# A change to a kernel

A Trainium2 kernel in Tile for eight cores. Each change is traced through the code before it is run; then its result is given, and at the end why.

## The reference

~~~python
import jax, jax.numpy as jnp
from jax import lax
import numpy as np
D_MODEL = 1024
BATCH = 1
SEQ = 1024
DEPTH = 1
D_FF = 2816
POOL_WIDTH = D_MODEL // 2
POOL_WINDOWS = (2, 4, 8, 16)
N_POOL_GROUPS = len(POOL_WINDOWS)
POOL_GROUP = POOL_WIDTH // N_POOL_GROUPS
N_SB_HEADS = 8
SB_HEAD_DIM = 64
SB_WIDTH = N_SB_HEADS * SB_HEAD_DIM
Q_BLOCK = 128
IN_WIDTH = POOL_WIDTH + 3 * SB_WIDTH + 2 * D_MODEL
RMS_EPS = 1e-6
kernel_name = "macaron_pool_stickbreaking_gated_hybrid"
def rmsnorm(x, g):
    xf = x.astype(jnp.float32)
    r = lax.rsqrt(jnp.mean(xf * xf, axis=-1, keepdims=True) + RMS_EPS)
    return (xf * r * g.astype(jnp.float32)).astype(x.dtype)
def swiglu(x, w_gate_up, w_down):
    gu = x @ w_gate_up
    g, u = jnp.split(gu, 2, axis=-1)
    return (jax.nn.silu(g) * u) @ w_down
def causal_pool_mixer(xp, w_group, pool_scale):
    b, s, _ = xp.shape
    xg = xp.reshape(b, s, N_POOL_GROUPS, POOL_GROUP)
    pos = jnp.arange(s, dtype=jnp.int32)
    outs = []
    for gi, w in enumerate(POOL_WINDOWS):
        xi = xg[:, :, gi, :].astype(jnp.float32)
        cs = jnp.cumsum(xi, axis=1)
        lower = jnp.concatenate([jnp.zeros((b, w, POOL_GROUP), cs.dtype), cs[:, : s - w]], axis=1)
        count = jnp.minimum(pos + 1, w).astype(jnp.float32)[None, :, None]
        mean = (cs - lower) / count
        outs.append((mean - xi).astype(xp.dtype))
    y = jnp.stack(outs, axis=2)
    y = jnp.einsum('bsgc,gcd->bsgd', y, w_group)
    return y.reshape(b, s, POOL_WIDTH) * pool_scale
def stick_breaking_attention(q, k, v):
    s_len = q.shape[2]
    scale = 1.0 / np.sqrt(SB_HEAD_DIM)
    outs = []
    for blk in range(s_len // Q_BLOCK):
        i0, i1 = blk * Q_BLOCK, (blk + 1) * Q_BLOCK
        qb = q[:, :, i0:i1]
        kb = k[:, :, :i1]
        vb = v[:, :, :i1]
        z = jnp.einsum('bhqd,bhkd->bhqk', qb, kb).astype(jnp.float32) * scale
        qpos = jnp.arange(i0, i1)[:, None]
        kpos = jnp.arange(i1)[None, :]
        mask = kpos < qpos
        log_beta = jax.nn.log_sigmoid(z)
        log_1m_beta = jnp.where(mask, jax.nn.log_sigmoid(-z), 0.0)
        log_a = log_beta + lax.cumsum(log_1m_beta, axis=3, reverse=True) - log_1m_beta
        a = jnp.where(mask, jnp.exp(log_a), 0.0)
        outs.append(jnp.einsum('bhqk,bhkd->bhqd', a.astype(vb.dtype), vb))
    return jnp.concatenate(outs, axis=2)
def gated_mixer_block(u, w_in, pool_w_group, pool_scale, w_branch_pool, w_branch_attn, w_out):
    b, s, _ = u.shape
    proj = u @ w_in
    o1 = POOL_WIDTH
    o2 = o1 + SB_WIDTH
    o3 = o2 + SB_WIDTH
    o4 = o3 + SB_WIDTH
    xp = proj[..., :o1]
    q = proj[..., o1:o2].reshape(b, s, N_SB_HEADS, SB_HEAD_DIM).transpose(0, 2, 1, 3)
    k = proj[..., o2:o3].reshape(b, s, N_SB_HEADS, SB_HEAD_DIM).transpose(0, 2, 1, 3)
    v = proj[..., o3:o4].reshape(b, s, N_SB_HEADS, SB_HEAD_DIM).transpose(0, 2, 1, 3)
    gate_logits = proj[..., o4:]
    y_pool = causal_pool_mixer(xp, pool_w_group, pool_scale) @ w_branch_pool
    o_sb = stick_breaking_attention(q, k, v).transpose(0, 2, 1, 3).reshape(b, s, SB_WIDTH)
    y_sb = o_sb @ w_branch_attn
    g = jax.nn.sigmoid(gate_logits.astype(jnp.float32)).astype(u.dtype)
    g_pool, g_sb = jnp.split(g, 2, axis=-1)
    return (g_pool * y_pool + g_sb * y_sb) @ w_out
def setup_float32(seed: int = 0) -> dict:
    key = jax.random.key(0)
    ks = jax.random.split(key, 20)
    f32 = jnp.float32
    def w(k, shape, fan_in):
        return jax.random.normal(k, shape, f32) * (fan_in ** -0.5)
    def gain(k, shape):
        return 1.0 + 0.05 * jax.random.normal(k, shape, f32)
    L = DEPTH
    return {
        "x": jax.random.normal(ks[0], (BATCH, SEQ, D_MODEL), f32),
        "ffn1_norm": gain(ks[1], (L, D_MODEL)),
        "ffn1_w_gate_up": w(ks[2], (L, D_MODEL, 2 * D_FF), D_MODEL),
        "ffn1_w_down": w(ks[3], (L, D_FF, D_MODEL), D_FF),
        "mix_norm": gain(ks[4], (L, D_MODEL)),
        "w_in": w(ks[5], (L, D_MODEL, IN_WIDTH), D_MODEL),
        "pool_w_group": w(ks[6], (L, N_POOL_GROUPS, POOL_GROUP, POOL_GROUP), POOL_GROUP),
        "pool_scale": gain(ks[7], (L, POOL_WIDTH)),
        "w_branch_pool": w(ks[8], (L, POOL_WIDTH, D_MODEL), POOL_WIDTH),
        "w_branch_attn": w(ks[9], (L, SB_WIDTH, D_MODEL), SB_WIDTH),
        "w_out": w(ks[10], (L, D_MODEL, D_MODEL), D_MODEL),
        "ffn2_norm": gain(ks[11], (L, D_MODEL)),
        "ffn2_w_gate_up": w(ks[12], (L, D_MODEL, 2 * D_FF), D_MODEL),
        "ffn2_w_down": w(ks[13], (L, D_FF, D_MODEL), D_FF),
        "final_norm": gain(ks[14], (D_MODEL,)),
    }
def reference_float32(x, ffn1_norm, ffn1_w_gate_up, ffn1_w_down, mix_norm, w_in, pool_w_group,
              pool_scale, w_branch_pool, w_branch_attn, w_out, ffn2_norm, ffn2_w_gate_up,
              ffn2_w_down, final_norm):
    h = x
    for l in range(DEPTH):
        h = h + 0.5 * swiglu(rmsnorm(h, ffn1_norm[l]), ffn1_w_gate_up[l], ffn1_w_down[l])
        u = rmsnorm(h, mix_norm[l])
        h = h + gated_mixer_block(u, w_in[l], pool_w_group[l], pool_scale[l],
                                  w_branch_pool[l], w_branch_attn[l], w_out[l])
        h = h + 0.5 * swiglu(rmsnorm(h, ffn2_norm[l]), ffn2_w_gate_up[l], ffn2_w_down[l])
    return rmsnorm(h, final_norm)
_drawn_inputs = setup_float32
def setup_float32(seed=0):
    import zlib
    import numpy as np
    out = dict(_drawn_inputs(seed))
    spreads = {}
    factors = {'pool_scale': 2.817, 'ffn2_norm': 3.247}
    for name, (base, spread) in spreads.items():
        noise = np.random.default_rng([zlib.crc32(name.encode()), seed]).standard_normal(out[name].shape)
        drawn = base * np.exp(spread * noise) if base else spread * noise
        out[name] = __import__('jax').numpy.asarray(drawn.astype(out[name].dtype))
    for name, factor in factors.items():
        out[name] = (out[name] * factor).astype(out[name].dtype)
    return out
def setup_inputs():
    return {k: jnp.asarray(v).astype(jnp.bfloat16) for k, v in setup_float32(0).items()}
def reference(**inputs):
    out = reference_float32(**{k: v.astype(jnp.float32) for k, v in inputs.items()})
    return jax.tree.map(lambda v: v.astype(jnp.bfloat16), out)
~~~

## The kernel

This version passes the check below.

~~~python
import contextlib
import ml_dtypes
import numpy as np
import concourse.bass as bass
from concourse import mybir
from concourse.libnrt import PhysicalAddress, get_dma_mask_from_physical, logical_to_physical_core_id
BF = mybir.dt.bfloat16
F32 = mybir.dt.float32
ACT = mybir.ActivationFunctionType
ALU = mybir.AluOpType
P = 128
EPS = 1e-6
FF = 1408
CH = [(0, 512), (512, 512), (1024, 384)]
WINDOWS = (2, 4, 8, 16)
def input_shard_spec():
    return {
        "x": (None, ("core_a", "core_b"), None),
        "ffn1_w_down": (None, "hbm", None),
        "ffn2_w_down": (None, "hbm", None),
    }
def _consts():
    i = np.arange(P)
    ident = np.eye(P, dtype=np.float32)
    negt = -(i[:, None] >= i[None, :]).astype(np.float32)
    negone = -np.ones((P, P), np.float32)
    strict = (i[:, None] < i[None, :])
    mask01 = strict.astype(np.float32)
    maskadd = np.where(strict, 0.0, -1e30).astype(np.float32)
    sq = np.concatenate([ident, negt, negone, mask01, maskadd], axis=1)
    band = np.zeros((8, P, 4, P), np.float32)
    halo = np.zeros((8, 16, 4, P), np.float32)
    for r in range(8):
        for g, w in enumerate(WINDOWS):
            for s in range(P):
                pos = r * P + s
                cnt = min(pos + 1, w)
                for d in range(w):
                    if pos - d < 0:
                        break
                    if s - d >= 0:
                        band[r, s - d, g, s] += 1.0 / cnt
                    else:
                        halo[r, 16 + s - d, g, s] += 1.0 / cnt
                band[r, s, g, s] -= 1.0
    bf = ml_dtypes.bfloat16
    return sq.astype(bf), band.reshape(8, P, 512).astype(bf), halo.reshape(8, 16, 512).astype(bf)
def _peer(arm, rank):
    me = arm.logical % 8
    node = arm.node_id_4
    src = logical_to_physical_core_id(arm.logical, node)
    dst = logical_to_physical_core_id(arm.logical - me + rank, node)
    pa = PhysicalAddress.from_phys(dst)
    return pa, get_dma_mask_from_physical(src, dst)
def _fan(arm, per=2):
    me = arm.logical % 8
    taken, out = 0, {}
    order = sorted(range(8), key=lambda r: bin(_peer(arm, r)[1]).count("1"))
    for r in order:
        pa, mask = _peer(arm, r)
        free = mask & ~taken
        es = [e for e in range(16) if free >> e & 1][:per]
        assert len(es) == per
        m = sum(1 << e for e in es)
        taken |= m
        out[r] = (pa, m)
    return out
def kernel(tc, ins, outs):
    nc = tc.nc
    E = mybir.EngineType
    sq_np, band_np, halo_np = _consts()
    sq_d = nc.inline_tensor(sq_np, name="csq")
    band_d = nc.inline_tensor(band_np, name="cband")
    halo_d = nc.inline_tensor(halo_np, name="chalo")
    out = outs[0]
    ORDERED = {E.PE, E.SP, E.Pool, E.Activation}
    es = contextlib.ExitStack()
    with es:
        cp = es.enter_context(tc.sbuf_pool(name="cp", bufs=1))
        wp = es.enter_context(tc.sbuf_pool(name="wp", bufs=12))
        rp = es.enter_context(tc.sbuf_pool(name="rp", bufs=8))
        sb = es.enter_context(tc.sbuf_pool(name="sb", bufs=2))
        ps = es.enter_context(tc.psum_pool(name="ps", bufs=2))
        def mm_tile(name):
            return ps.tile([P, 512], F32, name=name, tag="mm", bufs=4)
        def tr_tile(name):
            return ps.tile([P, 8, P], BF, name=name, tag="tr", bufs=2)
        def acc_tile(name):
            return ps.tile([P, 512], F32, name=name, tag="acc", bufs=2)
        rx1 = cp.tile([P, 1024], BF, name="rx1")
        qkr = cp.tile([P, 8, 256], BF, name="qkr")
        vr = cp.tile([P, 8, P], BF, name="vr")
        hal = cp.tile([P, 512], BF, name="hal")
        otr = cp.tile([P, 4, P], BF, name="otr")
        u2 = cp.tile([P, 2, 8, P], BF, name="u2")
        r2p = cp.tile([P, 1], F32, name="r2p")
        rxe = cp.tile([P, 1024], BF, name="rxe")
        rxl = cp.tile([P, 1024], BF, name="rxl")
        every = cp.tile([P, 7, 1024], BF, name="every")
        jt = nc.tensor.partition_id() % 2
        csq = cp.tile([P, 5, P], BF, name="csq_s")
        ident, negt, negone, mask01, maskadd = (csq[:, k, :] for k in range(5))
        sq_v = sq_d[:, :].rearrange("p (a b) -> p a b", a=5)
        xs = [rp.tile([P, 1024], BF, name=f"xs{t}", tag="t2") for t in range(2)]
        grow = cp.tile([28, P], BF, name="grow")
        nc.sync.dma_start(out=xs[0][:], in_=ins["x"][0, 0:P, :])
        nc.scalar.dma_start(out=grow[0:8, :], in_=ins["ffn1_norm"][0].rearrange("(a p) -> a p", p=P))
        nc.sync.dma_start(out=csq[:, 0:1, :], in_=sq_v[:, 0:1, :])
        nc.scalar.dma_start(out=xs[1][:], in_=ins["x"][0, P:2 * P, :])
        pid = nc.sync.partition_id()
        j = pid % 2
        neghalf = cp.tile([P, 2], F32, name="neghalf")
        nc.gpsimd.memset(neghalf[:], -0.5)
        warm = cp.tile([P, 1], F32, name="warm")
        nc.scalar.activation(warm[:], neghalf[:, 0:1], ACT.Silu)
        zeros = rp.tile([P, 512], BF, name="zeros", tag="t2")
        nc.gpsimd.memset(zeros[:], 0.0)
        nc.vector.memset(hal[:], 0.0)
        nc.vector.memset(qkr[64:P, :, :], 0.0)
        nc.vector.memset(vr[:, :, 64:P], 0.0)
        halo = cp.tile([P, 4, P], BF, name="halo")
        nc.vector.memset(halo[:], 0.0)
        S_RX1, S_QK, S_V, S_HAL, S_OT, S_U2, S_R2, S_E, S_L, S_OUT = 0, 1, 2, 3, 4, 5, 6, 7, 9, 12
        cc = es.enter_context(tc.collective(
            replica_groups=[list(range(8))],
            shared_outs=[t[:] for t in (rx1, qkr, vr, hal, otr, u2, r2p, rxe, rxl, every)],
            sems=S_OUT + 7,
        ))
        order = contextlib.ExitStack()
        order.enter_context(tc.manual_schedule(engines=ORDERED))
        def after(dma, *sources):
            for s in sources:
                tc.add_manual_dep(dma.ins, s.ins.name, mybir.DependencyInfo(
                    mybir.DependencyClass.Sync, mybir.DependencyReason.DATA), reason="load behind an exchange")
        def load_gu(n, c, which, pieces=1):
            o, w = CH[c]
            t = wp.tile([P, 8, w], BF, name=f"w{which}{c}_{n}", tag="w")
            col = j * FF + (2 * FF if which == "u" else 0) + o
            src = ins[f"ffn{n}_w_gate_up"][0, :, bass.ds(col, w)].rearrange("(k p) n -> p k n", p=P)
            s = 8 // pieces
            d = [nc.sync.dma_start(out=t[:, a * s:a * s + s, :], in_=src[:, a * s:a * s + s, :]) for a in range(pieces)]
            return t, d[0]
        def load_rows(name, ap, a, b):
            t = wp.tile([P, b - a, 1024], BF, name=name, tag="w")
            d = nc.sync.dma_start(out=t[:], in_=ap.rearrange("(k p) n -> p k n", p=P)[:, a:b, :])
            return t, d
        def load_in(nm, o):
            t = wp.tile([P, 8, 512], BF, name=f"win_{nm}", tag="w")
            d = nc.sync.dma_start(out=t[:], in_=ins["w_in"][0].rearrange("(k p) n -> p k n", p=P)[:, :, o:o + 512])
            return t, d
        DN = ((0, 4), (4, 8), (8, 11))
        wgu, wd = {1: [], 2: []}, {1: [], 2: []}
        wgu[1].append((load_gu(1, 0, "g", 4)[0], load_gu(1, 0, "u", 4)[0]))
        wgu[1].append((load_gu(1, 1, "g", 2)[0], load_gu(1, 1, "u", 2)[0]))
        for a, nm in ((1, "mix_norm"), (2, "ffn2_norm")):
            nc.sync.dma_start(out=grow[8 * a:8 * a + 8, :], in_=ins[nm][0].rearrange("(a p) -> a p", p=P))
        nc.sync.dma_start(out=grow[24:28, :], in_=ins["pool_scale"][0].rearrange("(a p) -> a p", p=P))
        wgu[1].append((load_gu(1, 2, "g")[0], load_gu(1, 2, "u")[0]))
        for a, b in DN:
            wd[1].append(load_rows(f"wd{a}_1", ins["ffn1_w_down"][0], a, b)[0])
        win = {}
        xo = cp.tile([P, 1024], BF, name="xo")
        nc.sync.dma_start(out=xo[:], in_=ins["x"][0, bass.ds(j * P, P), :])
        win["k"] = load_in("k", 1024)[0]
        win["q"] = load_in("q", 512)[0]
        mark = cp.tile([P, 16], F32, name="mark")
        marks = []
        def send(fn, engines=(E.Pool,)):
            for arm in tc.SwitchCoreId(list(engines), n=256):
                fn(arm)
            if E.SP not in engines:
                n = len(marks)
                marks.append(nc.gpsimd.memset(mark[:, n:n + 1], 0.0))
                return marks[-1]
        def to_pair(arm, dst, src, sem, one=False):
            pa, mask = _peer(arm, (arm.logical % 8) ^ 1)
            cc.remote_dma(dst, src, remote_sem=cc.sems[sem], pid=pa.pnc, routing_id=pa.rid, dma_engine_mask=1 if one else mask)
        gT = cp.tile([P, 28], F32, name="gT")
        id32 = cp.tile([P, P], F32, name="id32")
        nc.vector.tensor_copy(id32[:], ident)
        class Rms:
            def __init__(self, name):
                self.ss = sb.tile([P, 4], F32, name="ss")
                self.name, self.n, self.ms = name, 0, None
            def add(self, hb, lo, hi):
                junk = sb.tile([P, 512], BF, name="junk", bufs=1)
                nc.scalar.activation(junk[:, 0:hi - lo], hb[:, lo:hi], ACT.Square, scale=1.0 / 32.0, accum_out=self.ss[:, self.n:self.n + 1])
                self.n += 1
            def sum(self):
                for i in range(self.n):
                    ms = sb.tile([P, 1], F32, name="ms", bufs=4)
                    if i == 0:
                        nc.vector.tensor_scalar(ms[:], self.ss[:, 0:1], EPS, None, op0=ALU.add)
                    else:
                        nc.vector.tensor_tensor(ms[:], self.ms[:], self.ss[:, i:i + 1], op=ALU.add)
                    self.ms = ms
                return self.ms
            def done(self):
                if self.ms is None:
                    self.sum()
                r = cp.tile([P, 1], F32, name=self.name)
                nc.gpsimd.tensor_tensor(r[:], self.ms[:], neghalf[:, 0:1], op=ALU.pow)
                return r
        def spread(r, out):
            a = acc_tile("rb")
            nc.tensor.matmul(a[:, 0:P], lhsT=r[:, 0:1].to_broadcast([P, P]), rhs=id32[:], start=True, stop=True)
            nc.scalar.copy(out, a[:, 0:P])
        class Flip:
            def __init__(self, hb, g0, uT, bank=tr_tile):
                self.hb, self.g0, self.uT, self.bank = hb, g0, uT, bank
                self.tp = {}
            def pe(self, *groups):
                for ks in groups:
                    tp = self.bank("tp")
                    for i, k in enumerate(ks):
                        nc.tensor.transpose(tp[:, i, :], self.hb[:, k * P:(k + 1) * P], ident)
                        self.tp[k] = (tp, i)
            def act(self, ks):
                for k in ks:
                    tp, i = self.tp[k]
                    nc.scalar.activation(self.uT[:, k, :], tp[:, i, :], ACT.Copy, scale=gT[:, self.g0 + k:self.g0 + k + 1])
            def dve(self, ks):
                tp, i = self.tp[ks[0]]
                a, n = ks[0], len(ks)
                g = gT[:, self.g0 + a:self.g0 + a + n].unsqueeze(2).to_broadcast([P, n, P])
                nc.vector.tensor_tensor(self.uT[:, a:a + n, :], tp[:, i:i + n, :], g, op=ALU.mult)
        class Ffn:
            def __init__(self, n, uT, rb):
                self.n, self.uT, self.rb = n, uT, rb
                self.hT = sb.tile([P, 11, 2, P], BF, name="hT", tag="wide", bufs=1)
            def bank(self):
                return mm_tile("gu")
            def mm(self, bank, which, c, b, ks, ts=slice(0, 2), joint=False):
                w = wgu[self.n][c][which]
                out = bank[:].rearrange("p (w t n) -> p w t n", w=2, t=2)[:, which, ts, :]
                for k in ks:
                    nc.tensor.matmul(out, lhsT=w[:, k, b * P:(b + 1) * P], rhs=self.uT[:, ts, k, :],
                                     start=k == 0 and not (joint and which), stop=k == 7 and not (joint and not which), skip_group_check=joint)
            def finish(self, bank, c, b, ts=slice(0, 2)):
                n = ts.stop - ts.start
                t = sb.tile([P, 2, 2, P], F32, name="gut")
                v = bank[:].rearrange("p (w t n) -> p w t n", w=2, t=2)
                for w in range(2) if n == 2 else (slice(0, 2),):
                    if n == 2:
                        nc.vector.tensor_tensor(t[:, w, :, :], v[:, w, :, :], self.rb[:], op=ALU.mult)
                    else:
                        i = ts.start
                        nc.vector.tensor_tensor(t[:, :, i, :], v[:, :, i, :], self.rb[:, i, :].unsqueeze(1).to_broadcast([P, 2, P]), op=ALU.mult)
                s = sb.tile([P, 2, P], BF, name="silu")
                nc.scalar.activation(s[:, ts, :], t[:, 0, ts, :], ACT.Silu)
                nc.vector.tensor_tensor(self.hT[:, CH[c][0] // P + b, ts, :], s[:, ts, :], t[:, 1, ts, :], op=ALU.mult)
            def gates(self, c):
                n = CH[c][1] // P
                banks = [self.bank() for _ in range(n)]
                for k in range(8):
                    for b in range(n):
                        self.mm(banks[b], 0, c, b, (k,))
                return banks
            def ups(self, c, banks):
                for b, bank in enumerate(banks):
                    self.mm(bank, 1, c, b, range(8))
                    self.finish(bank, c, b)
            def chunk(self, c, ahead=1):
                n = CH[c][1] // P
                banks = {}
                for b in range(n):
                    for g in range(b, max(ahead, b + 1)):
                        if g not in banks:
                            banks[g] = self.bank()
                            self.mm(banks[g], 0, c, g, range(8))
                    self.mm(banks[b], 1, c, b, range(8))
                    self.finish(banks[b], c, b)
            def down(self, slot, acc, lo, hi, ks):
                for k in ks:
                    if isinstance(slot, int):
                        w = self.hT[:, k, slot, :]
                    else:
                        w = self.hT[:, k, bass.ds(slot, 1), :].rearrange("p o n -> p (o n)")
                    nc.tensor.matmul(acc, lhsT=w, rhs=wd[self.n][k // 4][:, k % 4, lo:hi], start=k == 0, stop=k == 10)
            def partial(self, slot, rx, sem, resid):
                acc = [acc_tile("dacc") for _ in range(2)]
                tx = rp.tile([P, 1024], BF, name=f"tx{self.n}", tag="t2")
                self.down(slot, acc[0][:], 0, 512, range(11))
                nc.scalar.copy(tx[:, 0:512], acc[0][:])
                self.down(slot, acc[1][:], 512, 1024, range(11))
                nc.vector.tensor_copy(tx[:, 512:1024], acc[1][:])
                sent = send(lambda arm: to_pair(arm, rx[:], tx[:], sem))
                cc.wait_inc(cc.sems[sem], 16, acquire=[rx[:]])
                t = sb.tile([P, 1024], F32, name="resid", tag="mid", bufs=1)
                for n in range(2):
                    s = slice(n * 512, n * 512 + 512)
                    nc.vector.scalar_tensor_tensor(t[:, s], rx[:, s], 0.5, resid[:, s], op0=ALU.mult, op1=ALU.add)
                return t, sent
        def half_add(h, acc, t, lo, hi):
            nc.vector.scalar_tensor_tensor(h[:, lo:hi], acc, 0.5, t[:, lo:hi], op0=ALU.mult, op1=ALU.add)
        xT = sb.tile([P, 2, 8, P], BF, name="xT", tag="mid", bufs=1)
        fx = [Flip(xs[0], 0, xT[:, 0]),
              Flip(xs[1], 0, xT[:, 1], lambda name: ps.tile([P, 8, P], BF, name=name, tag="acc", bufs=2))]
        busy = mm_tile("busy")
        def warm_up(n):
            for _ in range(n):
                nc.tensor.matmul(busy[:], lhsT=zeros[:, 0:P], rhs=zeros[:], start=True, stop=True)
        warm_up(5)
        F1 = Ffn(1, xT, None)
        fx[0].pe(range(0, 5))
        gps = acc_tile("gps")
        nc.tensor.matmul(gps[:, 0:8], lhsT=grow[0:8, :], rhs=ident[0:8, 0:8], start=True, stop=True)
        nc.vector.tensor_copy(gT[:, 0:8], gps[:, 0:8])
        fx[0].pe(range(5, 8))
        fx[0].dve((0, 1))
        fx[0].dve((2, 3, 4))
        fx[0].act(range(5, 8))
        fx[1].pe(range(0, 5), range(5, 8))
        fx[1].dve((0, 1))
        fx[1].dve((2, 3, 4))
        fx[1].act(range(5, 8))
        b0 = F1.gates(0)
        rb1 = cp.tile([P, 2, P], F32, name="rb1")
        rq = [Rms("r1a"), Rms("r1b")]
        for t in range(2):
            rq[t].add(xs[t], 0, 512)
            rq[t].add(xs[t], 512, 1024)
        rq = [q.done() for q in rq]
        for t in range(2):
            spread(rq[t], rb1[:, t, :])
        F1.rb = rb1
        F1.ups(0, b0)
        F1.chunk(1, 3)
        gps = acc_tile("gps")
        nc.tensor.matmul(gps[:, 0:28], lhsT=grow[:], rhs=ident[0:28, 0:28], start=True, stop=True)
        nc.vector.tensor_copy(gT[:, 8:28], gps[:, 8:28])
        F1.chunk(2)
        t1, sent = F1.partial(1 - jt, rx1, S_RX1, xo)
        win["x"], d = load_in("x", 0)
        after(d, sent)
        win["v"] = load_in("v", 1536)[0]
        win["g0"] = load_in("g0", 2048)[0]
        h1 = cp.tile([P, 1024], BF, name="h1")
        ao = [acc_tile("dacc") for _ in range(2)]
        F1.down(jt, ao[0][:], 0, 512, range(11))
        half_add(h1, ao[0][:], t1, 0, 512)
        uT = rp.tile([P, 8, P], BF, name="uT", tag="t2")
        f1 = Flip(h1, 8, uT)
        rm = Rms("rmix")
        F1.down(jt, ao[1][:], 512, 1024, range(8))
        f1.pe((0, 1), (2, 3))
        f1.dve((0, 1))
        f1.act((2, 3))
        rm.add(h1, 0, 512)
        F1.down(jt, ao[1][:], 512, 1024, range(8, 11))
        def turned(bank, nm, b, ks):
            for k in ks:
                nc.tensor.matmul(bank[:, b * P:(b + 1) * P], lhsT=win[nm][:, k, b * P:(b + 1) * P], rhs=uT[:, k, :],
                                 start=k == 0 and b == 0, stop=k == 7 and b == 3, skip_group_check=True)
        def turned4(bank, nm, ks):
            for b in range(4):
                turned(bank, nm, b, ks)
        def quad(bank):
            return bank[:].rearrange("p (b n) -> p b n", b=4)
        kp, qp = mm_tile("p_k"), mm_tile("p_q")
        turned4(kp, "k", range(4))
        half_add(h1, ao[1][:, 0:256], t1, 512, 768)
        rm.add(h1, 512, 768)
        half_add(h1, ao[1][:, 256:512], t1, 768, 1024)
        rm.add(h1, 768, 1024)
        f1.pe((4, 5), (6, 7))
        r1 = rm.done()
        f1.dve((4, 5))
        f1.act((6, 7))
        turned4(qp, "q", range(4))
        turned4(kp, "k", range(4, 8))
        R1 = cp.tile([P, P], F32, name="R1")
        spread(r1, R1[:])
        R1b = R1[:].unsqueeze(1).to_broadcast([P, 4, P])
        qks = rp.tile([P, 4, 2, P], BF, name="qks", tag="t2")
        nc.vector.tensor_tensor(qks[:, :, 1, :], quad(kp), R1b, op=ALU.mult)
        turned4(qp, "q", range(4, 8))
        nc.vector.scalar_tensor_tensor(qks[:, :, 0, :], quad(qp), 0.125, R1b, op0=ALU.mult, op1=ALU.mult)
        def fan_out(arm, src, dst, sem):
            tr = []
            for h, (pa, m) in _fan(arm).items():
                tr.append(bass.RemoteDMATransfer(
                    dma_engine_mask=m, srcs=[src(h)],
                    dsts=[bass.Dst(dst, rid=pa.rid, pnc=pa.pnc, write_sem=cc.sems[sem].sem)], alu_op=0))
            cc.remote_dma_fused(tr)
        qk_sent = send(lambda arm: fan_out(
            arm, lambda h: qks[(h % 2) * 64:(h % 2) * 64 + 64, h // 2, :, :], qkr[0:64, arm.logical % 8, :], S_QK))
        win["g1"], d = load_in("g1", 2560)
        after(d, qk_sent)
        nc.sync.dma_start(out=csq[:, 1:5, :], in_=sq_v[:, 1:5, :])
        band = cp.tile([P, 4, P], BF, name="band")
        nc.sync.dma_start(out=band[:], in_=band_d[bass.ds(pid, 1), :, :].rearrange("o p (g s) -> (o p) g s", g=4))
        nc.sync.dma_start(out=halo[0:16, :, :], in_=halo_d[bass.ds(pid, 1), :, :].rearrange("o p (g s) -> (o p) g s", g=4))
        wgr = cp.tile([P, 4, P], BF, name="wgr")
        nc.sync.dma_start(out=wgr[:], in_=ins["pool_w_group"][0].rearrange("g c d -> c g d"))
        def rows(nm):
            a = mm_tile(f"p_{nm}")
            for k in range(8):
                nc.tensor.matmul(a[:], lhsT=uT[:, k, :], rhs=win[nm][:, k, :], start=k == 0, stop=k == 7)
            return a
        xpp = rows("x")
        xrow = cp.tile([P, 512], BF, name="xrow")
        nc.vector.tensor_scalar(xrow[:], xpp[:], r1[:, 0:1], None, op0=ALU.mult)
        vp = rows("v")
        vrow = cp.tile([P, 512], BF, name="vrow")
        nc.vector.tensor_scalar(vrow[:], vp[:], r1[:, 0:1], None, op0=ALU.mult)
        def halo_v(arm):
            pa, mask = _peer(arm, (arm.logical + 1) % 8)
            m = sum(1 << e for e in [e for e in range(16) if mask >> e & 1][:4])
            cc.remote_dma(hal[0:16, :], xrow[112:128, :], remote_sem=cc.sems[S_HAL], pid=pa.pnc, routing_id=pa.rid, dma_engine_mask=m)
            fan_out(arm, lambda h: vrow[:, h * 64:(h + 1) * 64], vr[:, arm.logical % 8, 0:64], S_V)
        v_sent = send(halo_v)
        cc.wait_inc(cc.sems[S_QK], 16, acquire=[qkr[:]])
        cc.wait_inc(cc.sems[S_HAL], 4, acquire=[hal[:]])
        cc.wait_inc(cc.sems[S_V], 16, acquire=[vr[:]])
        wbp, d = load_rows("wbp", ins["w_branch_pool"][0], 0, 4)
        after(d, v_sent)
        win["g2"] = load_in("g2", 3072)[0]
        win["g3"] = load_in("g3", 3584)[0]
        wba, _ = load_rows("wba", ins["w_branch_attn"][0], 0, 4)
        wo = [load_rows("wo0", ins["w_out"][0], 0, 4)[0]]
        th = cp.tile([P, 16, P], BF, name="th")
        glr = {}
        def keep(gi, a):
            glr[gi] = sb.tile([P, 4, P], F32, name="glr", bufs=3)
            nc.vector.tensor_tensor(glr[gi][:], quad(a), R1b, op=ALU.mult)
        def logits(gi):
            a = mm_tile("gl")
            turned4(a, f"g{gi}", range(8))
            keep(gi, a)
        def gate(gi):
            nc.scalar.activation(th[:, 4 * gi:4 * gi + 4, :], glr[gi][:], ACT.Tanh, scale=0.5)
        sp_all = sb.tile([P, 36, P], BF, name="sp", tag="wide", bufs=1)
        ssum_all = sb.tile([P, 28, P], BF, name="ssum", tag="mid", bufs=1)
        sp, ssum = [], []
        for jj in range(8):
            o = jj * (17 - jj) // 2
            sp.append(sp_all[:, o:o + 8 - jj, :])
            o -= jj
            ssum.append(ssum_all[:, o:o + 7 - jj, :])
        def first_pass(jj, between=lambda: None):
            for lo, hi in ((4, 8), (0, 4)):
                a0 = max(lo, jj)
                if a0 >= hi:
                    continue
                n = hi - a0
                z = mm_tile("z")
                nc.tensor.matmul(z[:, :n * P], lhsT=qkr[:, jj, P:2 * P], rhs=qkr[:, a0:hi, 0:P], start=True, stop=True)
                nc.scalar.activation(sp[jj][:, a0 - jj:hi - jj, :], z[:, :n * P].rearrange("p (a b) -> p a b", b=P), ACT.Softplus)
                between()
            nc.vector.tensor_tensor(sp[jj][:, 0, :], sp[jj][:, 0, :], mask01, op=ALU.mult)
            if jj > 0:
                if jj < 7:
                    nc.vector.tensor_tensor(ssum[jj - 1][:, 1:, :], sp[jj][:, 1:, :], ssum[jj][:], op=ALU.add)
                nc.vector.tensor_copy(ssum[jj - 1][:, 0, :], sp[jj][:, 0, :])
        mpT = rp.tile([P, 8, P], BF, name="mpT", tag="t2")
        def branch(a, w, src, n):
            for b in range(4):
                c = (4 * n + b) * P
                for k in range(4):
                    nc.tensor.matmul(a[:, b * P:(b + 1) * P], lhsT=w[:, k, c:c + P], rhs=src[:, k, :], start=k == 0, stop=k == 3)
        yb = {}
        def pool_out(n):
            yb[n] = acc_tile("yb")
            branch(yb[n], wbp, y2T, n)
        def pool_gated(n):
            s = slice(4 * n, 4 * n + 4)
            nc.vector.scalar_tensor_tensor(mpT[:, s, :], th[:, s, :], 1.0, quad(yb[n]), op0=ALU.add, op1=ALU.mult)
        gl0 = acc_tile("gl0")
        pieces = [(b, range(k, k + 4)) for b in range(4) for k in (0, 4)]
        def piece():
            if pieces:
                turned(gl0, "g0", *pieces.pop(0))
        for jj in (7, 6, 5, 4):
            first_pass(jj)
        for jj in (3, 2, 1, 0):
            first_pass(jj, piece)
        keep(0, gl0)
        yp = acc_tile("yp")
        for g in range(4):
            cs = slice(g * P, (g + 1) * P)
            nc.tensor.matmul(yp[:, cs], lhsT=xrow[:, cs], rhs=band[:, g, :], start=True, stop=False)
            nc.tensor.matmul(yp[:, cs], lhsT=hal[:, cs], rhs=halo[:, g, :], start=False, stop=True)
        ypT = cp.tile([P, 512], BF, name="ypT")
        nc.vector.tensor_copy(ypT[:], yp[:])
        logits(1)
        y2 = acc_tile("y2")
        for g in range(4):
            cs = slice(g * P, (g + 1) * P)
            nc.tensor.matmul(y2[:, cs], lhsT=wgr[:, g, :], rhs=ypT[:, cs], start=True, stop=True)
        y2T = cp.tile([P, 4, P], BF, name="y2T")
        nc.vector.tensor_tensor(y2T[:], quad(y2), gT[:, 24:28].unsqueeze(2).to_broadcast([P, 4, P]), op=ALU.mult)
        oS = rp.tile([64, 1024], BF, name="oS", tag="t2")
        oacc = {4: acc_tile("oacc"), 0: acc_tile("oacc")}
        units = [(4, jj) for jj in (4, 5, 6, 7, 3, 2, 1, 0)] + [(0, jj) for jj in (0, 1, 2, 3)]
        late = []
        def values(lo, jj, at, n):
            hi = lo + 4
            first, last = (4, 0) if lo else (0, 3)
            nc.tensor.matmul(oacc[lo][:, (4 - n) * P:512], lhsT=vr[:, jj, :], rhs=at[:, :n * P], start=jj == first, stop=jj == last, skip_group_check=True)
            if jj == last:
                (nc.vector.tensor_copy if lo else nc.scalar.copy)(oS[:, lo * P:lo * P + 512], oacc[lo][0:64, :])
        for lo, jj in units:
            hi = lo + 4
            a0 = max(lo, jj)
            n = hi - a0
            L = mm_tile("L")
            nc.tensor.matmul(L[:, :n * P], lhsT=qkr[:, jj, P:2 * P], rhs=qkr[:, a0:hi, 0:P], start=True, stop=False)
            if a0 == jj:
                nc.tensor.matmul(L[:, 0:P], lhsT=ident, rhs=maskadd, start=False, stop=False)
            s0 = max(a0, jj + 1)
            if s0 < hi:
                nc.tensor.matmul(L[:, (s0 - a0) * P:n * P], lhsT=negone, rhs=ssum[jj][:, s0 - jj - 1:hi - jj - 1, :], start=False, stop=False)
            nc.tensor.matmul(L[:, :n * P], lhsT=negt, rhs=sp[jj][:, a0 - jj:hi - jj, :], start=False, stop=True)
            at = sb.tile([P, 512], BF, name="at", bufs=5)
            nc.scalar.activation(at[:, :n * P], L[:, :n * P], ACT.Exp)
            late.append((lo, jj, at, n))
            if len(late) > 3:
                values(*late.pop(0))
        while late:
            values(*late.pop(0))
        back_sent = send(lambda arm: fan_out(
            arm, lambda h: oS[:, h * P:(h + 1) * P], otr[(arm.logical % 2) * 64:(arm.logical % 2) * 64 + 64, arm.logical % 8 // 2, :], S_OT))
        cc.wait_inc(cc.sems[S_OT], 16, acquire=[otr[:]])
        t, d = load_rows("wo1", ins["w_out"][0], 4, 8)
        after(d, back_sent)
        wo.append(t)
        wgu[2].append((load_gu(2, 0, "g")[0], load_gu(2, 0, "u")[0]))
        g1_2 = load_gu(2, 1, "g")[0]
        gfin = cp.tile([P, 1024], BF, name="gfin")
        gate(0)
        gate(1)
        logits(2)
        pool_out(0)
        pool_gated(0)
        pool_out(1)
        pool_gated(1)
        gate(2)
        mT = rp.tile([P, 8, P], BF, name="mT", tag="t2")
        def merge(n):
            a = mm_tile("ya")
            branch(a, wba, otr, n)
            s = slice(4 * n, 4 * n + 4)
            ms_ = sb.tile([P, 4, P], BF, name="ms_")
            nc.vector.scalar_tensor_tensor(ms_[:], th[:, 8 + 4 * n:12 + 4 * n, :], 1.0, quad(a), op0=ALU.add, op1=ALU.mult)
            nc.vector.tensor_tensor(mT[:, s, :], mpT[:, s, :], ms_[:], op=ALU.add)
        def out_part(n, ks):
            for k in ks:
                nc.tensor.matmul(oa[n][:], lhsT=mT[:, k, :], rhs=wo[k // 4][:, k % 4, n * 512:(n + 1) * 512], start=k == 0, stop=k == 7)
        merge(0)
        logits(3)
        gate(3)
        merge(1)
        oa = [acc_tile("oa") for _ in range(2)]
        out_part(0, range(4))
        out_part(1, range(4))
        h2 = cp.tile([P, 1024], BF, name="h2")
        f2 = Flip(h2, 16, u2[:, 1])
        r2m = Rms("r2o")
        def half2(lo, hi):
            half_add(h2, oa[lo // 512][:, lo % 512:(hi - 1) % 512 + 1], h1, lo, hi)
        out_part(0, range(4, 8))
        half2(0, 256)
        half2(256, 512)
        out_part(1, range(4, 6))
        f2.pe((0, 1))
        f2.act((0, 1))
        out_part(1, (6,))
        f2.pe((2, 3))
        f2.dve((2, 3))
        out_part(1, (7,))
        r2m.add(h2, 0, 512)
        half2(512, 768)
        r2m.add(h2, 512, 768)
        half2(768, 1024)
        r2m.add(h2, 768, 1024)
        r2 = r2m.done()
        rb2 = cp.tile([P, 2, P], F32, name="rb2")
        F2 = Ffn(2, u2, rb2)
        own, peer = slice(1, 2), slice(0, 1)
        b0 = [F2.bank() for _ in range(4)]
        for b in range(4):
            F2.mm(b0[b], 0, 0, b, range(4), own, joint=True)
        f2.pe((4, 5), (6, 7))
        f2.dve((4, 5))
        f2.act((6, 7))
        for b in range(4):
            F2.mm(b0[b], 1, 0, b, range(4), own, joint=True)
        for b in range(4):
            F2.mm(b0[b], 0, 0, b, range(4, 8), own, joint=True)
        spread(r2, rb2[:, 1, :])
        for b in range(4):
            F2.mm(b0[b], 1, 0, b, range(4, 8), own, joint=True)
        def u2_send(arm):
            to_pair(arm, u2[:, 0], u2[:, 1], S_U2)
            to_pair(arm, r2p[:], r2[:], S_R2, one=True)
        u2_sent = send(u2_send)
        cc.wait_inc(cc.sems[S_U2], 16, acquire=[u2[:, 0]])
        cc.wait_inc(cc.sems[S_R2], 1, acquire=[r2p[:]])
        t, d = load_gu(2, 1, "u")
        after(d, u2_sent)
        wgu[2].append((g1_2, t))
        wgu[2].append((load_gu(2, 2, "g")[0], load_gu(2, 2, "u")[0]))
        for a, b in DN:
            wd[2].append(load_rows(f"wd{a}_2", ins["ffn2_w_down"][0], a, b)[0])
        nc.sync.dma_start(out=gfin[:], in_=ins["final_norm"].rearrange("(o n) -> o n", o=1).to_broadcast([P, 1024]))
        for b in range(4):
            F2.finish(b0[b], 0, b, own)
            F2.mm(b0[b], 0, 0, b, range(8), peer)
            F2.mm(b0[b], 1, 0, b, range(8), peer)
            if b == 0:
                spread(r2p, rb2[:, 0, :])
        for b in range(4):
            F2.finish(b0[b], 0, b, peer)
        F2.chunk(1)
        F2.chunk(2)
        order.close()
        order.enter_context(tc.manual_schedule(engines=ORDERED | {E.DVE}))
        parts = wp.tile([P, 2, 1024], F32, name="parts", tag="w")
        bfs = [wp.tile([P, 4, 1024], BF, name=f"bfs{i}", tag="w") for i in range(2)]
        class Last:
            def __init__(self, i, slot, ranges, rx, sem):
                self.slot, self.ranges, self.rx, self.sem = slot, ranges, rx, sem
                self.s = parts[:, i, :]
                self.tx, self.h3, self.hg, self.fin = (bfs[i][:, k, :] for k in range(4))
                self.acc = []
                self.rf = Rms(f"r3_{i}")
            def part(self, i, tile):
                lo, hi = self.ranges[i]
                a = tile(f"dacc{i}")[:, 0:hi - lo]
                F2.down(self.slot, a, lo, hi, range(11))
                nc.scalar.copy(self.tx[:, lo:hi], a)
                self.acc.append(a)
            def swap(self, i):
                lo, hi = self.ranges[i]
                send(lambda arm: to_pair(arm, self.rx[:, lo:hi], self.tx[:, lo:hi], self.sem + i))
                cc.wait_inc(cc.sems[self.sem + i], 16, acquire=[self.rx[:, lo:hi]])
            def own(self, i):
                lo, hi = self.ranges[i]
                half_add(self.s, self.acc[i], h2, lo, hi)
            def total(self, i):
                lo, hi = self.ranges[i]
                nc.vector.scalar_tensor_tensor(self.h3[:, lo:hi], self.rx[:, lo:hi], 0.5, self.s[:, lo:hi], op0=ALU.mult, op1=ALU.add)
            def square(self, i):
                self.rf.add(self.h3, *self.ranges[i])
            def gain(self, i):
                lo, hi = self.ranges[i]
                nc.vector.tensor_tensor(self.hg[:, lo:hi], self.h3[:, lo:hi], gfin[:, lo:hi], op=ALU.mult)
            def scale(self, r):
                nc.vector.tensor_scalar(self.fin, self.hg, r[:, 0:1], None, op0=ALU.mult)
        te = Last(0, jt, ((0, 512), (512, 1024)), rxe, S_E)
        tl = Last(1, 1 - jt, ((0, 512), (512, 832), (832, 1024)), rxl, S_L)
        def gather(rest, t):
            def run(arm):
                me = arm.logical % 8
                if me:
                    if me in rest:
                        pa, mask = _peer(arm, 0)
                        cc.remote_dma(every[:, me - 1, :], t.fin, remote_sem=cc.sems[S_OUT + me - 1], pid=pa.pnc, routing_id=pa.rid, dma_engine_mask=mask)
                    return
                rows = out[0].rearrange("(r p) n -> r p n", p=P)
                for r in rest:
                    if r == 0:
                        nc.sync.dma_start(out=rows[0], in_=t.fin)
                        continue
                    n = bin(get_dma_mask_from_physical(
                        logical_to_physical_core_id(arm.logical + r, arm.node_id_4),
                        logical_to_physical_core_id(arm.logical, arm.node_id_4))).count("1")
                    cc.wait_inc(cc.sems[S_OUT + r - 1], n, acquire=[every[:, r - 1, :]])
                    nc.sync.dma_start(out=rows[r], in_=every[:, r - 1, :])
            send(run, engines=(E.Pool, E.SP))
        for i in range(2):
            te.part(i, acc_tile)
            te.swap(i)
            te.own(i)
        tl.part(0, acc_tile)
        for i in range(2):
            te.total(i)
            te.square(i)
        for i in range(2):
            te.gain(i)
        re_ = te.rf.done()
        tl.swap(0)
        tl.own(0)
        te.scale(re_)
        gather((1, 3, 5, 7), te)
        tl.part(1, acc_tile)
        tl.swap(1)
        tl.own(1)
        tl.total(0)
        tl.square(0)
        tl.gain(0)
        tl.part(2, mm_tile)
        tl.swap(2)
        tl.total(1)
        tl.square(1)
        tl.gain(1)
        tl.rf.sum()
        tl.own(2)
        tl.total(2)
        lo, hi = tl.ranges[2]
        ms = sb.tile([P, 1], F32, name="msf")
        junk2 = sb.tile([P, 192], BF, name="junk2", tag="junk", bufs=1)
        nc.vector.tensor_tensor_reduce(out=junk2[:], in0=tl.h3[:, lo:hi], in1=tl.h3[:, lo:hi], scale=1.0 / 1024.0, scalar=tl.rf.ms[:, 0:1],
                                       op0=ALU.mult, op1=ALU.add, accum_out=ms[:])
        tl.rf.ms = ms
        rl = tl.rf.done()
        tl.gain(2)
        tl.scale(rl)
        gather((0, 2, 4, 6), tl)
        order.close()
~~~

## The check

Each version is built for the chip and then run in the instruction-level simulator with its race detector on. The run must end, and the outputs must be finite and agree with the reference within bounds. A version can fail by a data race, a semaphore race, a deadlock, NaN or inf, wrong values, a read of memory that it has not written, or a refusal by the build. The simulator fills memory that was never written with NaN and refuses most reads of bytes that still belong to an earlier tile. Tile gives a tile its slot at its first write; tiles of one tag take their slots in the order in which the code first writes them, while other ready work may be reordered; a deadlock over slots is found when the kernel is built. The race detector takes semaphore waits and drains, with what follows from them, as order. Queue order serves between TensorE's matmuls and transposes, except in the row-tile case below; on another engine it does not order a compute instruction's write after an earlier compute instruction's read, whatever the distance. It also counts as data races, when nothing orders them, two engines on one PSUM bank and 32-partition quadrant, reads included; two matmuls from different row tiles of one tiling mode into one bank and quadrant; and two Pool instructions in which different Q7 cores both read or both write the same 16 partitions, the cores being counted from each operand's start partition. A wait on an engine's compute instruction covers its earlier compute instructions. Most reads of SBUF or PSUM bytes last written under another tensor's name are refused, padding included.

## Change 1, to the kernel above

~~~diff
--- before.py
+++ after.py
@@ -96,7 +96,7 @@
         r2p = cp.tile([P, 1], F32, name="r2p")
         rxe = cp.tile([P, 1024], BF, name="rxe")
         rxl = cp.tile([P, 1024], BF, name="rxl")
-        every = cp.tile([P, 7, 1024], BF, name="every")
+        every = cp.tile([P, 7, 1026], BF, name="every")
         jt = nc.tensor.partition_id() % 2
         csq = cp.tile([P, 5, P], BF, name="csq_s")
         ident, negt, negone, mask01, maskadd = (csq[:, k, :] for k in range(5))
@@ -120,11 +120,11 @@
         nc.vector.memset(vr[:, :, 64:P], 0.0)
         halo = cp.tile([P, 4, P], BF, name="halo")
         nc.vector.memset(halo[:], 0.0)
-        S_RX1, S_QK, S_V, S_HAL, S_OT, S_U2, S_R2, S_E, S_L, S_OUT = 0, 1, 2, 3, 4, 5, 6, 7, 9, 12
+        S_RX1, S_QK, S_V, S_HAL, S_OT, S_U2, S_R2, S_E, S_L, S_OUT, S_DONE, S_AHEAD = 0, 1, 2, 3, 4, 5, 6, 7, 9, 12, 19, 24
         cc = es.enter_context(tc.collective(
             replica_groups=[list(range(8))],
             shared_outs=[t[:] for t in (rx1, qkr, vr, hal, otr, u2, r2p, rxe, rxl, every)],
-            sems=S_OUT + 7,
+            sems=S_AHEAD + 1,
         ))
         order = contextlib.ExitStack()
         order.enter_context(tc.manual_schedule(engines=ORDERED))
@@ -165,16 +165,17 @@
         win["q"] = load_in("q", 512)[0]
         mark = cp.tile([P, 16], F32, name="mark")
         marks = []
-        def send(fn, engines=(E.Pool,)):
+        def send(fn, engines=(E.Pool,), marked=True):
             for arm in tc.SwitchCoreId(list(engines), n=256):
                 fn(arm)
-            if E.SP not in engines:
+            if E.SP not in engines and marked:
                 n = len(marks)
                 marks.append(nc.gpsimd.memset(mark[:, n:n + 1], 0.0))
                 return marks[-1]
-        def to_pair(arm, dst, src, sem, one=False):
+        def to_pair(arm, dst, src, sem, one=False, done=None):
             pa, mask = _peer(arm, (arm.logical % 8) ^ 1)
-            cc.remote_dma(dst, src, remote_sem=cc.sems[sem], pid=pa.pnc, routing_id=pa.rid, dma_engine_mask=1 if one else mask)
+            cc.remote_dma(dst, src, remote_sem=cc.sems[sem], local_sem=None if done is None else cc.sems[done],
+                          pid=pa.pnc, routing_id=pa.rid, dma_engine_mask=1 if one else mask)
         gT = cp.tile([P, 28], F32, name="gT")
         id32 = cp.tile([P, P], F32, name="id32")
         nc.vector.tensor_copy(id32[:], ident)
@@ -195,10 +196,11 @@
                         nc.vector.tensor_tensor(ms[:], self.ms[:], self.ss[:, i:i + 1], op=ALU.add)
                     self.ms = ms
                 return self.ms
-            def done(self):
+            def done(self, r=None):
                 if self.ms is None:
                     self.sum()
-                r = cp.tile([P, 1], F32, name=self.name)
+                if r is None:
+                    r = cp.tile([P, 1], F32, name=self.name)
                 nc.gpsimd.tensor_tensor(r[:], self.ms[:], neghalf[:, 0:1], op=ALU.pow)
                 return r
         def spread(r, out):
@@ -617,23 +619,27 @@
         order.close()
         order.enter_context(tc.manual_schedule(engines=ORDERED | {E.DVE}))
         parts = wp.tile([P, 2, 1024], F32, name="parts", tag="w")
-        bfs = [wp.tile([P, 4, 1024], BF, name=f"bfs{i}", tag="w") for i in range(2)]
+        bfs = [wp.tile([P, 4096], BF, name=f"bfs{i}", tag="w") for i in range(2)]
         class Last:
-            def __init__(self, i, slot, ranges, rx, sem):
-                self.slot, self.ranges, self.rx, self.sem = slot, ranges, rx, sem
+            def __init__(self, i, slot, ranges, rx, sem, done):
+                self.slot, self.ranges, self.rx, self.sem, self.sent = slot, ranges, rx, sem, done
                 self.s = parts[:, i, :]
-                self.tx, self.h3, self.hg, self.fin = (bfs[i][:, k, :] for k in range(4))
+                self.tx, self.h3, self.hg = bfs[i][:, 0:1024], bfs[i][:, 1024:2048], bfs[i][:, 2048:3074]
+                self.fin = self.h3
+                self.r = self.hg[:, 1024:1026].bitcast(F32)
                 self.acc = []
                 self.rf = Rms(f"r3_{i}")
-            def part(self, i, tile):
+            def mm(self, i, tile):
                 lo, hi = self.ranges[i]
                 a = tile(f"dacc{i}")[:, 0:hi - lo]
                 F2.down(self.slot, a, lo, hi, range(11))
-                nc.scalar.copy(self.tx[:, lo:hi], a)
                 self.acc.append(a)
+            def copy(self, i):
+                lo, hi = self.ranges[i]
+                nc.scalar.copy(self.tx[:, lo:hi], self.acc[i])
             def swap(self, i):
                 lo, hi = self.ranges[i]
-                send(lambda arm: to_pair(arm, self.rx[:, lo:hi], self.tx[:, lo:hi], self.sem + i))
+                send(lambda arm: to_pair(arm, self.rx[:, lo:hi], self.tx[:, lo:hi], self.sem + i, done=self.sent + i), marked=False)
                 cc.wait_inc(cc.sems[self.sem + i], 16, acquire=[self.rx[:, lo:hi]])
             def own(self, i):
                 lo, hi = self.ranges[i]
@@ -646,57 +652,82 @@
             def gain(self, i):
                 lo, hi = self.ranges[i]
                 nc.vector.tensor_tensor(self.hg[:, lo:hi], self.h3[:, lo:hi], gfin[:, lo:hi], op=ALU.mult)
-            def scale(self, r):
-                nc.vector.tensor_scalar(self.fin, self.hg, r[:, 0:1], None, op0=ALU.mult)
-        te = Last(0, jt, ((0, 512), (512, 1024)), rxe, S_E)
-        tl = Last(1, 1 - jt, ((0, 512), (512, 832), (832, 1024)), rxl, S_L)
-        def gather(rest, t):
-            def run(arm):
-                me = arm.logical % 8
-                if me:
-                    if me in rest:
-                        pa, mask = _peer(arm, 0)
-                        cc.remote_dma(every[:, me - 1, :], t.fin, remote_sem=cc.sems[S_OUT + me - 1], pid=pa.pnc, routing_id=pa.rid, dma_engine_mask=mask)
-                    return
-                rows = out[0].rearrange("(r p) n -> r p n", p=P)
-                for r in rest:
-                    if r == 0:
-                        nc.sync.dma_start(out=rows[0], in_=t.fin)
-                        continue
-                    n = bin(get_dma_mask_from_physical(
-                        logical_to_physical_core_id(arm.logical + r, arm.node_id_4),
-                        logical_to_physical_core_id(arm.logical, arm.node_id_4))).count("1")
-                    cc.wait_inc(cc.sems[S_OUT + r - 1], n, acquire=[every[:, r - 1, :]])
-                    nc.sync.dma_start(out=rows[r], in_=every[:, r - 1, :])
-            send(run, engines=(E.Pool, E.SP))
-        for i in range(2):
-            te.part(i, acc_tile)
-            te.swap(i)
-            te.own(i)
-        tl.part(0, acc_tile)
-        for i in range(2):
-            te.total(i)
-            te.square(i)
-        for i in range(2):
-            te.gain(i)
-        re_ = te.rf.done()
+            def scale(self):
+                nc.vector.tensor_scalar(self.fin, self.hg[:, 0:1024], self.r, None, op0=ALU.mult)
+        te = Last(0, jt, ((0, 512), (512, 1024)), rxe, S_E, S_DONE)
+        tl = Last(1, 1 - jt, ((0, 512), (512, 832), (832, 1024)), rxl, S_L, S_DONE + 2)
+        rows = out[0].rearrange("(r p) n -> r p n", p=P)
+        AHEAD = 832
+        def engines_to_first(arm, rank):
+            return bin(get_dma_mask_from_physical(
+                logical_to_physical_core_id(arm.logical - arm.logical % 8 + rank, arm.node_id_4),
+                logical_to_physical_core_id(arm.logical - arm.logical % 8, arm.node_id_4))).count("1")
+        def to_first(arm, lo, hi, src, done=None):
+            me = arm.logical % 8
+            pa, mask = _peer(arm, 0)
+            dst = every[:, me - 1, lo:hi].bitcast(mybir.dt.uint32)
+            cc.remote_dma(dst, src.bitcast(mybir.dt.uint32), remote_sem=cc.sems[S_OUT + me - 1], local_sem=done and cc.sems[done],
+                          pid=pa.pnc, routing_id=pa.rid, dma_engine_mask=mask)
+        def gather_e(arm):
+            me = arm.logical % 8
+            if me % 2:
+                to_first(arm, 0, 1024, te.fin)
+            elif me == 0:
+                for r in (1, 3, 5, 7):
+                    cc.wait_inc(cc.sems[S_OUT + r - 1], engines_to_first(arm, r), acquire=[every[:, r - 1, :]])
+                    nc.sync.dma_start(out=rows[r], in_=every[:, r - 1, 0:1024])
+        def ahead_l(arm):
+            if arm.logical % 8 in (2, 4, 6):
+                to_first(arm, 0, AHEAD, tl.hg[:, 0:AHEAD], S_AHEAD)
+        def gather_l(arm):
+            me = arm.logical % 8
+            if me in (2, 4, 6):
+                to_first(arm, AHEAD, 1026, tl.hg[:, AHEAD:1026])
+                cc.wait_inc(cc.sems[S_AHEAD], engines_to_first(arm, me), acquire_for_writing=[tl.hg[:, 0:AHEAD]], block_collective=True)
+            elif me == 0:
+                nc.sync.dma_start(out=rows[0], in_=tl.fin)
+                for r in (2, 4, 6):
+                    e = every[:, r - 1, :]
+                    cc.wait_inc(cc.sems[S_OUT + r - 1], 2 * engines_to_first(arm, r), acquire=[e])
+                    nc.vector.tensor_scalar(e[:, 0:1024], e[:, 0:1024], e[:, 1024:1026].bitcast(F32), None, op0=ALU.mult)
+                    nc.sync.dma_start(out=rows[r], in_=e[:, 0:1024])
+        te.mm(0, acc_tile)
+        te.copy(0)
+        te.swap(0)
+        te.own(0)
+        te.mm(1, acc_tile)
+        te.total(0)
+        te.square(0)
+        te.gain(0)
+        te.copy(1)
+        te.swap(1)
+        te.own(1)
+        tl.mm(0, acc_tile)
+        te.total(1)
+        te.square(1)
+        te.gain(1)
+        te.rf.done(te.r)
+        tl.copy(0)
         tl.swap(0)
+        te.scale()
         tl.own(0)
-        te.scale(re_)
-        gather((1, 3, 5, 7), te)
-        tl.part(1, acc_tile)
+        send(gather_e, engines=(E.Pool, E.SP))
+        tl.mm(1, acc_tile)
+        tl.total(0)
+        tl.copy(1)
+        tl.square(0)
+        tl.gain(0)
         tl.swap(1)
         tl.own(1)
-        tl.total(0)
-        tl.square(0)
-        tl.gain(0)
-        tl.part(2, mm_tile)
+        tl.mm(2, mm_tile)
+        tl.total(1)
+        tl.copy(2)
         tl.swap(2)
-        tl.total(1)
         tl.square(1)
         tl.gain(1)
+        send(ahead_l, marked=False)
+        tl.own(2)
         tl.rf.sum()
-        tl.own(2)
         tl.total(2)
         lo, hi = tl.ranges[2]
         ms = sb.tile([P, 1], F32, name="msf")
@@ -704,8 +735,11 @@
         nc.vector.tensor_tensor_reduce(out=junk2[:], in0=tl.h3[:, lo:hi], in1=tl.h3[:, lo:hi], scale=1.0 / 1024.0, scalar=tl.rf.ms[:, 0:1],
                                        op0=ALU.mult, op1=ALU.add, accum_out=ms[:])
         tl.rf.ms = ms
-        rl = tl.rf.done()
         tl.gain(2)
-        tl.scale(rl)
-        gather((0, 2, 4, 6), tl)
+        tl.rf.done(tl.r)
+        tl.scale()
+        send(gather_l, engines=(E.Pool, E.SP, E.DVE))
+        for t in (te, tl):
+            for i, (lo, hi) in enumerate(t.ranges):
+                cc.wait_inc(cc.sems[t.sent + i], 16, acquire_for_writing=[t.tx[:, lo:hi]], block_collective=True)
         order.close()
~~~

### Trace

1. Hunks in order.
 - `every` rows grow from 1024 to 1026 bf16.
 - New names `S_DONE = 19` and `S_AHEAD = 24`; `sems` becomes 25.
 - `send` gains `marked`; `to_pair` gains `done`, passed on as `local_sem`.
 - `Rms.done` may write into a given AP.
 - `bfs` becomes flat `[P, 4096]` (tag "w"), with `tx` 0:1024, `h3` 1024:2048, `hg` 2048:3074, `fin = h3`, and `r` = the last two bf16 of `hg` viewed as F32. `part` is split into `mm` and `copy`.
 - `gather` becomes `gather_e`, `ahead_l` and `gather_l`; even cores send unscaled `hg` in two parts, and core 0 scales on DVE.
 - The tail is reordered, and five closing waits are added.

2. Semaphore indices. `S_OUT + r - 1` for r = 1..7 covers 12..18. `te.sent + i` is 19, 20; `tl.sent + i` is 21, 22, 23; `S_AHEAD` is 24. `sems=25` covers index 24, and none collide. In `done and cc.sems[done]` the value is 24 or None, so the zero trap does not arise.

3. Layout and space. `hg[:, 1024:1026]` starts at element 3072, byte 6144, a multiple of 4; two bf16 make one F32, so `r` is `[P, 1]`. An `every` row is 2052 bytes, also a multiple of 4, so row starts, column 832 (byte 1664) and column 1024 (byte 2048) stay aligned. The Trainium skill's SBUF page asks for a start at a multiple of the element size, which holds. Widths 1024, 832 and 194 are even, so the uint32 views have 512, 416 and 97 elements. `bfs` stays 8192 bytes, the size of the other "w" tiles. `every` grows by 28 bytes while two small `cp` tiles, `r3_0` and `r3_1`, disappear. Space closes.

4. Is `fin = h3` overwritten while somebody still reads `h3`? For `te`: `total` writes h3, `square` reads it on ScalarE, `gain` reads it on DVE, `te.rf.done(te.r)` follows the squares, then `te.scale()` writes h3 reading `hg` and `r`. The Pool `pow` depends on `ms`, which depends on both squares' `ss`, so the write comes after the ScalarE reads; the tracked accesses give the same edge. For `tl`, `tensor_tensor_reduce` and `gain(2)` read h3 on DVE before `tl.scale()`, and the squares precede `rf.sum`. Nothing writes `te.h3` after `gather_e` sends it, and nothing writes `tl.h3` after `rows[0]` reads it.

5. Who writes the bytes of the two-part send? `ahead_l` comes after `gain(0)` (0:512) and `gain(1)` (512:832), exactly `AHEAD = 832`. The second part is 832:1026: `gain(2)` writes 832:1024 and `tl.rf.done(tl.r)` writes 1024:1026, both before `send(gather_l...)`. While the first DMA may still read 0:832, later writers of `hg` touch only 832 and up; `tl.scale` writes h3. No byte is shared with the pending read. The pair of bf16 that carries F32 bits could read as a bf16 NaN, but `to_first` moves it as uint32 and core 0 reads it by `bitcast(F32)`; no bf16 arithmetic sees it.

6. Can the wait on `S_OUT + r - 1` pass early on core 0 for r = 2, 4, 6? Both transfers from core r raise the same semaphore. The Trainium skill's DMA page warns of this for a partial threshold: a later transfer's completions can fill the count. Here each transfer contributes n = `engines_to_first`, the popcount of its mask, and the only wait asks for `2 * n`, the whole total. No proper subset of increments reaches it, so both have landed. Odd r has one transfer and waits n. The helper's source is `logical - me + rank` and its destination the group's first core, which are the source and destination of the sender's `_peer(arm, 0)`. The counts agree.

7. Local completions. `to_pair` uses the pair mask, whose remote wait of 16 shows sixteen engines; the closing waits ask 16 of a semaphore that one swap alone raises. `S_AHEAD` is raised and awaited only on cores 2, 4, 6, with that core's own popcount; one transfer uses it. How the library posts `local_sem` is not printed; one increment per engine is the reading under which every written count is consistent. The waits stand after their sends, so none precedes its producer. `tx` pieces are disjoint, and no writer touches a sent piece.

8. Core 0 on DVE. In the arm, `wait_inc(..., acquire=[e])` precedes `tensor_scalar(e[:, 0:1024], e[:, 0:1024], e[:, 1024:1026].bitcast(F32), ...)`, then SP stores `e[:, 0:1024]`. Source and destination coincide exactly, so the two-port warning about partial overlap does not apply. The scalar is F32 `[P, 1]` in the same partitions, legal for DVE. SP's read after DVE's write is a tracked dependency. `E.DVE` is in the switch's engines and in the second manual schedule. Columns 1024:1026 of odd rows stay unwritten, but only 0:1024 of those rows is read.

9. PSUM slots, tag "acc" with two: `te.mm(0)` takes one, `te.mm(1)` the other, `tl.mm(0)` the first again after `te.copy(0)` and `te.own(0)`, and `tl.mm(1)` the second after `te.copy(1)` and `te.own(1)`. All those readers are written before the reuse. `tl.mm(2)` takes an "mm" slot, whose four earlier users end in `finish`. ScalarE `copy` and DVE `own` read one bank, and Tile serializes two engines on one bank within a tensor.

10. Does the new order close a cycle? ScalarE runs `te.copy(0)`, `square(0)`, `copy(1)`. `square(0)` needs DVE `total(0)`, which needs the peer's first swap, which needs only the peer's `copy(0)` at the head of its queue. `total(1)` needs the peer's `copy(1)`, whose predecessor is already satisfiable. Pool puts `te.rf.done` before `tl.swap(0)`; it needs `te.square(1)`, which precedes `tl.copy(0)` on ScalarE anyway. For `tl`, `total(0)` precedes `copy(1)` written on ScalarE, but `copy(1)` reads only the PSUM result, and `square(0)` needs the peer's swap 0, sent earlier. `total(1)` needs swap 1, which needs the peer's `copy(1)`; that is before `square(0)`. `tl.copy(2)` then precedes `square(1)`, and `own(2)` precedes `total(2)`.

11. Core 0's waits in `gather_e` need odd cores' `te.scale`, which need only `te` swaps, and every core issues these before `gather_e`. Even if that wait sat on Pool, `tl.swap(0)` is before it on core 0. The odd cores send their part without waiting on core 0's `tl.swap(1)`. In `gather_l`, cores 2, 4, 6 depend on their own pairs only. No cycle.

12. Small state. `tl.rf.sum()` now follows `own(2)`, with `n = 2`, so it sums the two squares; the third part comes through `scalar=tl.rf.ms`. `ms` has four slots: two for `te`, two for `tl`. `junk2` shares the one "junk" slot after `square(1)`. The removed marks were used only by `after`, and no load hangs on the swaps. Values: `hg * r` is computed from the same bf16 `hg` as before, only on core 0 for rows 2, 4, 6.

13. Weighing. No step found a fault. The riskiest new access is core 0's DVE read of `every` rows filled by two transfers on one semaphore; `2 * engines_to_first(arm, r)` closes it. Remaining doubt lies in the unprinted handling of `local_sem` and `block_collective`. The forecast is a pass.

Verdict before the run: it passes the check (chance of passing: 80 in 100).

### Result

The version passed the check.

## Why change 1 passed

A near version produced NaN or inf:

~~~text
concourse.bass_interp.WorkerFailure: Worker process crashed during simulation: 3 (exit code 1)
Worker 3 raised bass_rust.NonfiniteError: bfs1_3351 has 1 nan elements, 0.004027061855670103%
~~~

From that version to this one:

~~~diff
--- before.py
+++ after.py
@@ -666,5 +666,6 @@
             me = arm.logical % 8
             pa, mask = _peer(arm, 0)
-            cc.remote_dma(every[:, me - 1, lo:hi], src, remote_sem=cc.sems[S_OUT + me - 1], local_sem=done and cc.sems[done],
+            dst = every[:, me - 1, lo:hi].bitcast(mybir.dt.uint32)
+            cc.remote_dma(dst, src.bitcast(mybir.dt.uint32), remote_sem=cc.sems[S_OUT + me - 1], local_sem=done and cc.sems[done],
                           pid=pa.pnc, routing_id=pa.rid, dma_engine_mask=mask)
         def gather_e(arm):
~~~

The easiest place to break is the last two bf16 columns of `tl.hg`. They are the F32 value `self.r = self.hg[:, 1024:1026].bitcast(F32)`, written by `tl.rf.done(tl.r)`, so the low half, taken alone as bf16, can have a NaN pattern although the number is finite; the high half keeps the exponent of the finite F32 and cannot.

`gather_l` sends `tl.hg[:, AHEAD:1026]`, 194 columns. The near version sent it as bf16. Its message names `bfs1` and one NaN in 0.004027 %, that is one of 24832 elements, and 128 × 194 = 24832: exactly this source. The only differing lines are the two `bitcast(mybir.dt.uint32)` views, so the simulator's check then judged integers, not halves of a float. The rule that a bf16 read is checked for finiteness comes from the message.

The views are legal: byte offsets 0, 1664 and 2048 and the 2052-byte rows are multiples of 4, as the SBUF page asks, and the widths are even. Core 0 reads the pair back through `.bitcast(F32)`, after `2 * engines_to_first(arm, r)`, the full total of both sends. The bytes moved are the same; the bf16 form on a chip is not run.

The trace in hindsight. Step 5 decided it: it noted that the pair "could read as a bf16 NaN" and closed it by the uint32 move, which the near run confirms. Step 13 ranked another access, the two sends on one semaphore, as riskiest.

False words: step 3, "the size of the other "w" tiles": the 384-column chunks and the (8, 11) down rows take 6144 bytes; 8192 is the largest. Step 12, "The removed marks were used only by `after`": `swap` discarded what `send` returned, so no `after` used them. Step 1, "even cores send unscaled": only 2, 4 and 6 do. Step 12, "only on core 0 for rows 2, 4, 6": `tl.scale()` stands outside the arms, so cores 2, 4 and 6 compute the product too and leave it unsent.

Step 7 rested on a guess about `local_sem`; the pass shows, for the simulator only, that the awaited counts are reached and that the `block_collective` waits end.

To carry over. When the bits of an F32 value are packed into a bf16 tile and sent with it, check the dtype under which each transfer reads those columns, because the low half of a finite float can be a bf16 NaN to the simulator.
